# A change to a kernel

A Trainium2 kernel in raw Bass. Each change is traced through the code before it is run; then its result is given, and at the end why.

## The inputs

From the reference program:

~~~python
D_MODEL = 1024
BATCH = 1
SEQ = 512
DEPTH = 2
N_A_LAYERS = DEPTH // 2
N_B_LAYERS = DEPTH - N_A_LAYERS
MLSTM_HEADS = 8
MLSTM_QK_DIM = D_MODEL // 2 // MLSTM_HEADS
MLSTM_V_DIM = D_MODEL // MLSTM_HEADS
MLSTM_CHUNK = 64
MLSTM_SPLITS = [MLSTM_HEADS * MLSTM_QK_DIM, MLSTM_HEADS * MLSTM_QK_DIM, MLSTM_HEADS * MLSTM_V_DIM,
                MLSTM_HEADS * MLSTM_V_DIM, MLSTM_HEADS, MLSTM_HEADS]
MLSTM_IN = sum(MLSTM_SPLITS)
FOX_HEADS = 16
FOX_HEAD_DIM = D_MODEL // FOX_HEADS
FOX_BLOCK = 128
D_FF = 2816
CONV_WIDTH = 3
EPS = 1e-6
GRID_W = 64
CTX_LEN = 256
CHUNK = 128
A_GROUPS = 4
A_W = D_MODEL // 2
A_GROUP_DIM = A_W // A_GROUPS
B_HEAD_DIM = 64
B_W = D_MODEL // 2
B_HEADS = B_W // B_HEAD_DIM
WIN_H = 8
WIN_W = 16
MIX_IN = 2 * A_W + 3 * B_W
MIX_OUT = A_W + B_W
CONV_K = 31
CONV_W = D_MODEL
FFN = 4 * D_MODEL
N_EVEN = (DEPTH + 1) // 2
N_ODD = DEPTH // 2
NEG = -1e30
_drawn_inputs = setup_inputs
def setup_inputs(seed=0):
    out = dict(first_inputs(seed))
    for name, value in second_inputs(seed + 1).items():
        if name != "x":
            out[name + "_2"] = value
    return out
def setup_inputs(seed=0):
    import zlib
    import numpy as np
    out = dict(_drawn_inputs(seed))
    spreads = {}
    factors = {'ctx_2': 7.063,
     'c_ctx_2': 3.069,
     'norm_g_2': 3.366,
     'ln_v_g_2': 8.0,
     'b_sp_2': 7.914,
     'rpb_2': 64.0,
     'b_pw1_2': 35.934,
     'b_dw_2': 26.412,
     'ln_c_g_2': 41.724,
     'ln_c_b_2': 64.0,
     'b_pw2_2': 64.0}
    for name, (base, spread) in spreads.items():
        noise = np.random.default_rng([zlib.crc32(name.encode()), seed]).standard_normal(out[name].shape)
        drawn = base * np.exp(spread * noise) if base else spread * noise
        out[name] = __import__('jax').numpy.asarray(drawn.astype(out[name].dtype))
    for name, factor in factors.items():
        out[name] = (out[name] * factor).astype(out[name].dtype)
    return out
~~~

## The kernel

This version passes the check below. Parts that the changes do not touch are left out, as marked.

~~~python
from contextlib import ExitStack
import concourse.bass as bass
from concourse import mybir
ALU = mybir.AluOpType
ACT = mybir.ActivationFunctionType
AX = mybir.AxisListType
F32 = mybir.dt.float32
F32R = mybir.dt.float32r
P = 128
T = 512
TB = T // P
D = 1024
DT = D // P
# ... lines 14 to 18 left out
FF1 = 2816
FF1_T = FF1 // P
FF2 = 4096
SLOTS = 4
KC = 4
# ... lines 24 to 32 stand in the diff
    ("norm_mix_pre", 16), ("norm_mix_post", 16), ("norm_ffn_pre", 16), ("norm_ffn_post", 16),
    ("mlstm_norm", 8), ("kv_norm", 8), ("ffn_conv_w", 264), ("ffn_conv_b", 88), ("norm_g_2", 32),
    ("ln_v_g_2", 4), ("b_pw1_2", 16), ("w_dw_2", 248), ("b_dw_2", 8), ("ln_c_g_2", 8), ("ln_c_b_2", 8),
    ("b_pw2_2", 8), ("final_g_2", 8), ("b_mod_2", 96), ("c_2", 8), ("c_ctx_2", 8), ("b_sp_2", 4),
]
ROW = {}
_n = 0
for _name, _rows in VECTORS:
    ROW[_name] = _n
    _n += _rows
VROWS = _n
VBLOCKS = -(-VROWS // P)
def vector_dmas():
    found = []
    for name, count in VECTORS:
        n = 0
        while n < count:
            r = ROW[name] + n
# ... lines 51 to 96 left out
def build(nc, a, out, consts):
    plan, chunks = linear_plan()
    with ExitStack() as ctx:
        arena = ctx.enter_context(nc.sbuf_tensor("arena", [P, 212736 // 4], F32))
        origin = 16512
        def at(name, offset, shape, dt=F32):
            return nc.alloc_sbuf_tensor_at(name, shape, dt, offset=origin + offset)
        def sem(name):
            return ctx.enter_context(nc.semaphore(name))
        K = 1024
        HP = 64
        X = at("X", 0, [P, DT, T])
        Y = at("Y", 16 * K, [P, DT, T])
# ... lines 110 to 119 left out
        VT = at("VT", 184 * K + 512, [P, VBLOCKS * P])
        S = at("S", 188 * K, [P, 4, T])
# ... lines 122 to 133 left out
        ident = small("ident", [P, P])
        mask_ts = small("mask_ts", [P, P])
        mask_st = small("mask_st", [P, P])
        ones = small("ones", [P, P])
# ... lines 138 to 149 left out
        cs = small("cs", [P, 16])
# ... lines 151 to 185 left out
        ct = at("ct", 152 * K, [P, DT, CTX])
# ... lines 187 to 199 left out
        nL = [[at(f"nL{e}_{b}", where, [P, T]) for b, where in enumerate(places)]
              for e, places in enumerate(((188 * K, 190 * K, 192 * K, 194 * K), (196 * K, 198 * K, 200 * K, 173 * K)))]
        sel = at("sel", 112 * K, [P, 2, 16 * HP])
        even_sq = at("even_sq", 120 * K, [P, 2, T])
        even_sum = at("even_sum", 124 * K, [P, T])
# ... lines 205 to 214 stand in the diff
        hi_done = sem("hi_done")
        lo_done = sem("lo_done")
        chunk_used = sem("chunk_used")
        pair_read = [sem(f"pair_read{p}") for p in range(2)]
        h_ready = sem("h_ready")
# ... lines 220 to 244 left out
        chain_d = sem("chain_d")
# ... lines 246 to 267 left out
        ml = {k: sem(f"ml_{k}") for k in ("bc", "n1", "e", "s", "p", "num", "den", "ss", "z", "f", "y", "t")}
        fx = {k: sem(f"fx_{k}") for k in ("bc", "n0", "s", "m", "e", "p", "t", "pt", "o", "y")}
        na = {k: sem(f"na_{k}") for k in ("s", "m", "e", "p", "t", "pt", "o", "y")}
        (rp_dma, tb_t, tb_r, tb_b, sg_y, nv_t, nv_c, tb_e, ctx_dma, ct_t, ct_c, wsp_dma, sg_t, sg_w, sg_dg, sg_bc, sg_b, sg_v,
         sg_r, sg_n, sg_m, glu_a, cv_d, cv_s, cv_m, cv_t, cv_y, cv_w, cv_pe, cv_v, cv_a, cv_x, cv_h, fin_t, fin_m, fin_c) = [
# ... lines 273 to 278 stand in the diff
        vt = lambda name, t: VT[:, ROW[name] + t:ROW[name] + t + 1]
        def group_of(name, g):
            return plan[name]["group"] + g
        def wait_read(eng, name, g):
            n = group_of(name, g)
            eng.wait_ge(pair_read[n % 2], n // 2 + 1)
        def wait_all_read(eng, name):
            last = plan[name]["groups"] - 1
# ... lines 287 to 289 left out
        used_after = lambda name: 4 + 2 * group_of(name, plan[name]["groups"])
        WARM = {"post0": 8, "post1": 8, "mlp0": 8, "odd": 8, "mlp1": 8, "final": 4, "conf": 10}
        def keep_warm(pe, name):
            for _ in range(WARM.get(name, 0)):
                pe.matmul(M[:, 2, 0:GC], ident[:], VT[:, 0:GC], start=True, stop=True, skip_group_check=True)
        ident4 = ident[:].unsqueeze(1).to_broadcast([P, TB, P])
        def h_ready_wait(eng, name, t):
            eng.wait_ge(h_ready, READY[name] + t + 1)
        def fill_act(act, name, ready, shift, after, n=T, after_upper=None, tiles=range(DT)):
            if after:
                act.wait_ge(chunk_used, after)
            for t in tiles:
                if t == KC and after_upper:
                    act.wait_ge(chunk_used, after_upper)
                h_ready_wait(act, name, t)
                if shift:
                    ins = act.activation(H_hi[:, t, 0:n], S[:, t % 4, 0:n], ACT.Identity, bias=shift(t))
# ... lines 307 to 309 left out
        def fill_dve(dve, name, produce, shift, after, n=T, after_upper=None):
            def low(t):
                if t == KC and after_upper:
                    dve.wait_ge(chunk_used, after_upper)
                dve.wait_ge(h_hi, FILL[name] + t + 1)
                if shift:
                    ins = dve.scalar_tensor_tensor(H_lo[:, t, 0:n], S[:, t % 4, 0:n], shift(t), H_hi[:, t, 0:n],
                                                   ALU.add, ALU.subtract)
                else:
                    ins = dve.tensor_tensor(H_lo[:, t, 0:n], S[:, t % 4, 0:n], H_hi[:, t, 0:n], ALU.subtract)
                ins.then_inc(h_lo, 1)
            if after:
                dve.wait_ge(chunk_used, after)
# ... lines 323 to 347 left out
        def squared_banks(act, stage, name, p, g):
            for m in range(2):
# ... lines 350 to 352 left out
                act.activation(SQ[:, m:m + 1, :], G[:, 2 * p + m:2 * p + m + 1, :], ACT.Square).then_inc(n_sq, 1)
                one = act.activation(Y[:, 2 * g + m:2 * g + m + 1, :], G[:, 2 * p + m:2 * p + m + 1, :], ACT.Copy)
            one.then_inc(pair_read[p], 1)
# ... lines 356 to 365 left out
        def norm_act(act, name, src, ready, blocks=TB):
# ... lines 367 to 373 left out
            act.activation(root[:, 0:n], M[:, 0, 0:n], ACT.Ln, bias=eps[:, 0:1], scale=1.0 / D).then_inc(n_sd, 1)
            act.wait_ge(n_sd, i + 1)
            act.activation(root[:, 0:n], root[:, 0:n], ACT.Exp, scale=-0.5).then_inc(n_row, 1)
        def unscaled_act(act, name, source, weight, after):
            first = 8 * NORM[name]
            for t in range(DT):
                act.wait_ge(x_ready, RESIDS[source] + t + 1)
                act.wait_ge(n_ss, first + t - 1)
                act.activation(SQ[:, t % 2, :], X[:, t, :], ACT.Square).then_inc(n_sq, 1)
                if t == 0:
                    act.wait_ge(chunk_used, after)
                act.activation(H_hi[:, t, :], X[:, t, :], ACT.Copy, scale=weight(t)).then_inc(h_hi, 1)
# ... lines 386 to 397 left out
        def pre_dve(dve, name, src, gain, shift, after, blocks=TB):
# ... lines 399 to 402 left out
        def residual_dve(dve, name, gain, between=None):
# ... lines 404 to 408 left out
            for t in range(DT):
                if t >= 4:
                    dve.wait_ge(x_ready, b + t - 3)
                dve.scalar_tensor_tensor(S[:, t % 4, :], Y[:, t, :], gain(t), row, ALU.mult, ALU.mult).then_inc(r_t, 1)
# ... lines 413 to 417 left out
        def split_hi(act, chunk):
            j = chunk % SLOTS
            act.wait_ge(raw_landed[j], 32 * (chunk // SLOTS + 1))
            act.wait_ge(chunk_used, chunk + 1)
# ... lines 422 to 426 left out
        def group_steps(eng, name, split, evacuate, spare=None):
            for g in range(plan[name]["groups"]):
                n = group_of(name, g)
                last = name in LAST_BANKS and g == plan[name]["groups"] - 1
                for chunk in (2 * n + 4, 2 * n + 5):
                    if chunk < chunks and not (last and chunk % 2):
                        split(eng, chunk)
                    if spare:
                        spare(chunk % 2)
                    yield
                if evacuate:
                    if not last:
                        eng.wait_ge(chunk_used, 2 * n + 6)
                    evacuate(g // 2, n % 2, g)
                    yield
        def in_last(name, g):
            return name in LAST_BANKS and g == plan[name]["groups"] - 1
        def last_bank_wait(eng, name, g, m):
            if m == 0:
                eng.wait_ge(bank_done, LAST_BANKS[name])
            else:
                eng.wait_ge(chunk_used, 2 * group_of(name, g) + 6)
        def held(eng, name, split):
            split(eng, 2 * group_of(name, plan[name]["groups"] - 1) + 5)
        def groups(eng, name, split, evacuate, spare=None):
            finish(group_steps(eng, name, split, evacuate, spare))
# ... lines 453 to 460 left out
        def ffn1_act(act, layer):
# ... lines 462 to 464 left out
            for part in range(3):
                def up(i, p, g):
                    u = g + (base + FFN_FIRST[part])
                    act.wait_ge(hid_l, g + (base + FFN_FIRST[part]) + 1)
                    for h in range(2):
# ... lines 470 to 474 left out
                        act.activation(S[:, h, :], SQ[:, h, :], ACT.Identity, bias=VT[:, ds(t + cb, 1)],
                                       scale=VT[:, ds(t + (cw + 88), 1)]).then_inc(f_a, 1)
# ... lines 477 to 479 left out
                    act.activation(hid_hi[:, ds(g, 1), :], S[:, 3:4, :], ACT.Copy).then_inc(hid_h, 1)
# ... lines 481 to 492 left out
                def down(i, p, g):
                    act.activation(two(Y, g), G[:, 2 * p:2 * p + 2, :], ACT.Copy).then_inc(pair_read[p], 1)
                groups(act, f"f{layer}_down{part}", split_hi,
                       (down, None, squares_act(act, f"fpost{layer}", Y, f"f{layer}_down2"))[part])
        def ffn1_dve(dve, link, layer, spare=None):
            base = HIDDEN[f"f{layer}"]
            cw = ROW["ffn_conv_w"] + 132 * layer
            for part in range(3):
                def up(i, p, g):
                    u = g + (base + FFN_FIRST[part])
                    def tap(h, j):
                        w = VT[:, ds(g + (FFN_FIRST[part] + 22 * h + cw + 44 * j), 1)]
                        k = 2 - j
                        return dve.scalar_tensor_tensor(S[:, h, k:T], SQ[:, h, 0:T - k], w, S[:, h, k:T],
                                                        ALU.mult, ALU.add)
# ... lines 508 to 511 left out
                    dve.tensor_tensor(SQ[:, 0, :], G[:, 2 * p, :], root, ALU.mult).then_inc(f_u, 1)
                    dve.tensor_tensor(SQ[:, 1, :], G[:, 2 * p + 1, :], root, ALU.mult).then_inc(pair_read[p], 1)
                    dve.wait_ge(f_a, u * 2 + 1)
                    tap(0, 1).then_inc(f_d, 1)
                    dve.wait_ge(f_d, u * 4 + 1)
                    tap(0, 0).then_inc(f_d, 1)
                    dve.wait_ge(f_a, u * 2 + 2)
                    tap(1, 1).then_inc(f_d, 1)
                    dve.wait_ge(f_d, u * 4 + 3)
                    tap(1, 0).then_inc(f_d, 1)
# ... lines 522 to 529 left out
                def down(i, p, g):
                    y = two(Y, g)
                    wait_read(dve, f"f{layer}_down{part - 1}", g)
                    if in_last(f"f{layer}_down{part}", g):
                        for m in range(2):
                            last_bank_wait(dve, f"f{layer}_down{part}", g, m)
                            y = Y[:, 2 * g + m, :]
                            dve.tensor_tensor(y, G[:, 2 * p + m, :], y, ALU.add).then_inc(pair_read[p] if m else bank_sum, 1)
                        return
                    dve.tensor_tensor(y, G[:, 2 * p:2 * p + 2, :], y, ALU.add).then_inc(pair_read[p], 1)
# ... lines 540 to 550 left out
        MOD_UNITS = [(layer, block, quarter) for layer in range(2) for block in range(12) for quarter in range(4)]
        def mod_loads(pool, first, end):
            for n in range(first, end):
                layer, block, quarter = MOD_UNITS[n]
# ... lines 555 to 559 left out
        def modulation_steps(dve, link, layer):
            first = 48 * layer
            for n in range(first, first + 48):
                _, block, quarter = MOD_UNITS[n]
# ... lines 564 to 568 left out
                for i, (vec, acc) in enumerate(sums):
                    if i:
                        yield
                    for kk in range(2):
                        k = 2 * quarter + kk
                        w, c = mod_w[:, n % 2, kk, :], cs[:, vec + k:vec + k + 1]
                        if k == 0:
                            one = dve.tensor_scalar(acc[:, cols], w, c, None, ALU.mult)
                        else:
                            one = dve.scalar_tensor_tensor(acc[:, cols], w, c, acc[:, cols], ALU.mult, ALU.add)
                        if kk == 0 or i < len(sums) - 1:
                            link(one)
                    if i == len(sums) - 1:
                        one.then_inc(mod_used, 1)
# ... lines 583 to 589 left out
        def pool_mod(pool):
# ... lines 591 to 594 left out
            pool.wait_ge(chunk_used, used_after("f1_down2"))
# ... lines 596 to 659 left out
        def mlstm_pe(pe, linear, linear_units, gate_rows, from_h, squares_behind):
# ... lines 661 to 674 left out
            def score(h, s, bank, col):
                hs = slice(HP * (h % 2), HP * (h % 2) + HP)
                return pe.matmul(M[:, bank, col:col + T - s * P], mK[hs, h // 2, s * P:s * P + P],
                                 mQ[hs, h // 2, s * P:T], start=(col == 0), stop=True, skip_group_check=True)
            def values(h):
# ... lines 680 to 683 left out
                for b in range(TB):
                    for s in range(b + 1):
                        mm = pe.matmul(M[:, 2 + b // 2, (b % 2) * (P + 1):(b % 2 + 1) * (P + 1)],
                                       m_part(h, s)[:, (b - s) * P:(b - s) * P + P], mV[:, s, h, :],
                                       start=(b % 2 == 0 and s == 0), stop=(b % 2 == 1 and s == b),
                                       skip_group_check=True)
# ... lines 690 to 1166 left out
        def fox_dve(dve, link):
# ... lines 1168 to 1243 left out
            def mixed(t):
                dve.wait_ge(h_hi, FILL["fox"] + t + 1)
                dve.tensor_tensor(H_lo[:, t, :], Y[:, t, :], H_hi[:, t, :], ALU.subtract).then_inc(h_lo, 1)
# ... lines 1247 to 1302 left out
        def bias_rows_pe(pe):
            pe.wait_ge(rp_dma, 64)
            pe.transpose(M[:, 2, 0:120], rp[:], ident[0:120, 0:120]).then_inc(tb_t, 1)
        def bias_bank(u):
            return M[:, 1 + 2 * (u % 2), :]
        def bias_unit(pe, u):
# ... lines 1309 to 1312 left out
            for c in range(8):
                for a in range(2):
                    mm = pe.matmul(bias_bank(u)[HP * a:HP * a + HP, HP * c:HP * c + HP],
                                   sel[:, u // 2 % 2, HP * (8 * (u % 2) + c):HP * (8 * (u % 2) + c) + HP],
                                   rm[:, a, :, :].rearrange("p h r -> p (h r)"), start=(c == 0), stop=(c == 7),
                                   skip_group_check=True)
            mm.then_inc(tb_b, 1)
        def bias_rows_act(act):
            act.wait_ge(tb_t, 1)
            t = M[:, 2, 0:120].rearrange("p (h r) -> p h r", r=15)
            for r in range(8):
                rs = slice(32 * (r % 4), 32 * (r % 4) + 32)
                act.activation(rm[rs, r // 4], t[rs, :, 7 - r:15 - r], ACT.Copy).then_inc(tb_r, 1)
# ... lines 1326 to 1345 left out
        def gating_stats(dve, link):
# ... lines 1347 to 1350 left out
            for j in range(16):
                one = dve.bn_stats(bn_parts[:, j, :], g_tm[:, j // 4, (j % 4) * P:(j % 4) * P + P])
            link(one)
            for j in range(16):
                one = dve.bn_aggr(bn[:, j, :], bn_parts[:, j, :])
            one.then_inc(sg_v, 1)
        def gating_centred(dve, link):
            dve.wait_ge(sg_r, 2)
            for j in range(16):
                v = g_tm[:, j // 4, (j % 4) * P:(j % 4) * P + P]
                one = dve.tensor_scalar(v, v, bn[:, j, 0:1], bn[:, j, 1:2], ALU.subtract, ALU.mult)
            one.then_inc(sg_n, 1)
        def gating_products(dve, link):
            dve.wait_ge(sg_b, 1)
            for g in range(4):
# ... lines 1366 to 1370 left out
                dve.tensor_tensor(Y[:, g, :], S[:, 2 + g % 2, :], Y[:, g, :], ALU.mult).then_inc(sg_y, 1)
# ... lines 1372 to 1376 left out
        NEAR_KEYS = ((0, 192), (64, 320), (192, 448), (320, 512))
        NEAR_BIAS = ((0, 192), (192, 448), (192, 448), (448, 640))
# ... lines 1379 to 1388 left out
        def near_pe(pe, linear, linear_units, from_h, squares_behind):
            even = from_h("even")
            def scores(n):
# ... lines 1392 to 1401 left out
                first, end = NEAR_KEYS[b]
                for e in range(2):
                    hs = slice(HP * e, HP * e + HP)
                    pe.matmul(near_scores(n, e)[:, NEAR_CTX[b]:NEAR_CTX[b] + CTX], nQ[hs, q, b * P:b * P + P], cK[hs, q, :], start=True,
                              stop=False, skip_group_check=True)
                for e in range(2):
                    hs = slice(HP * e, HP * e + HP)
# ... lines 1409 to 1411 left out
            def turn(n, e):
# ... lines 1413 to 1416 left out
                for s in range(4):
                    col = (s + 2 * (b == 0)) % 4 * P
# ... lines 1419 to 1445 left out
            for g in range(2):
                wait_read(pe, "n_v", g)
                for b in range(TB):
                    for m in range(2):
                        col = GC * (b % 2) + P * m
# ... lines 1451 to 1493 left out
        def near_act(act):
            def evacuations(name):
                g = int(name[3])
                def out(i, p, _):
                    for m in range(2):
                        if name[2] == "q":
                            one = act.activation(nQ[:, 2 * g + m, :].rearrange("p (q r c) -> p q r c", q=4, r=8),
                                                 G[:, 2 * p + m, :].rearrange("p (r q c) -> p q r c", q=4, r=8),
                                                 ACT.Copy, scale=0.125)
                        else:
                            one = act.activation(nK[:, 2 * g + m, :].rearrange("p (u r c) -> p u r c", u=8, r=8),
                                                 G[:, 2 * p + m, :].rearrange("p (r u c) -> p u r c", u=8, r=8),
                                                 ACT.Copy)
                    one.then_inc(pair_read[p], 1)
                return group_steps(act, name, split_hi, out)
            def values_out(i, p, g):
                for m in range(2):
# ... lines 1511 to 1513 left out
                    one = act.activation(dst[:, 7], src[:, 0], ACT.Copy)
                one.then_inc(pair_read[p], 1)
# ... lines 1516 to 1521 left out
            def turned(n, e):
# ... lines 1523 to 1528 left out
            def mixed(t):
# ... lines 1530 to 1533 left out
                act.activation(H_hi[:, t, :], Y[:, t, :], ACT.Copy).then_inc(h_hi, 1)
# ... lines 1535 to 1543 left out
            act.activation(bn[:, :, 1:2], bn[:, :, 1:2], ACT.Ln, bias=eps[:, 0:1]).then_inc(sg_r, 1)
            act.wait_ge(sg_r, 1)
            act.activation(bn[:, :, 1:2], bn[:, :, 1:2], ACT.Exp, scale=-0.5).then_inc(sg_r, 1)
# ... lines 1547 to 1557 left out
            for n in range(NEAR_STEPS):
# ... lines 1559 to 1567 left out
                if n == 8:
                    finish(work)
                    act.wait_ge(chunk_used, used_after("n_k1"))
# ... lines 1571 to 1578 left out
        def near_dve(dve, link):
# ... lines 1580 to 1589 left out
            def logits(n, e):
                q, b = n // TB, n % TB
                ctx_cols, local = slice(NEAR_CTX[b], NEAR_CTX[b] + CTX), slice(*NEAR_LOCAL[b])
                bias = tbias[:, 2 * q + e].rearrange("p u k -> p (u k)")[:, NEAR_BIAS[b][0]:NEAR_BIAS[b][1]]
# ... lines 1594 to 1612 left out
            def mixed(t):
                dve.wait_ge(h_hi, FILL["mix"] + t + 1)
                dve.tensor_tensor(H_lo[:, t, :], Y[:, t, :], H_hi[:, t, :], ALU.subtract).then_inc(h_lo, 1)
# ... lines 1616 to 1640 left out
        def add_to_x(dve, link, name, mod, first, behind=None, spare=None, norm=None):
            def evacuate(i, p, g):
                if behind:
                    wait_read(dve, behind, g)
                for m in range(2):
# ... lines 1646 to 1648 left out
                    one = dve.scalar_tensor_tensor(x, G[:, 2 * p + m:2 * p + m + 1, :], mod[:, ds(g * 2 + (m + first), 1)],
                                                   x, ALU.mult, ALU.add)
                    if m == 0 and in_last(name, g):
                        one.then_inc(bank_sum, 1)
                one.then_inc(pair_read[p], 1)
# ... lines 1654 to 1656 left out
        def ffn2_act(act, layer, then):
            for part in range(4):
                base = HIDDEN[f"s{layer}"] + 4 * part
                def up(i, p, g):
                    act.wait_ge(hid_l, g + (base + 1))
                    act.activation(S[:, 0:2, :], G[:, 2 * p:2 * p + 2, :], ACT.Relu).then_inc(pair_read[p], 1)
                    act.wait_ge(f_m, g + (base + 1))
                    act.activation(two(hid_hi, g), S[:, 2:4, :], ACT.Copy).then_inc(hid_h, 1)
                groups(act, f"s{layer}_up{part}", split_hi, up)
# ... lines 1666 to 1669 left out
                groups(act, f"s{layer}_down{part}", split_hi,
                       squares_act(act, then, X, f"s{layer}_down3") if part == 3 else None)
        def ffn2_dve(dve, link, layer):
# ... lines 1673 to 1675 left out
            for part in range(4):
# ... lines 1677 to 1681 left out
                    dve.tensor_tensor(two(hid_lo, g), S[:, 2:4, :], two(hid_hi, g), ALU.subtract).then_inc(hid_l, 1)
                groups(dve, f"s{layer}_up{part}", split_lo, up, spare)
                if layer == 0 and part == 3:
                    finish(modulation)
                    mod_first(dve, link, 1)
# ... lines 1687 to 1692 stand in the diff
                next(keys)
            squares_behind("fpost1")(3, 1)
            finish(keys)
            bias_rows_pe(pe)
            vals = linear_units("c_v", H_hi, H_lo, "T", need=from_h("ctx"), n=CTX)
            for _ in range(3):
# ... lines 1699 to 1704 left out
            pe.matmul(M[:, 0, :], ones[:], even_sum[:], start=True, stop=True).then_inc(n_ss, 1)
# ... lines 1706 to 1709 left out
            def ffn2(layer, then):
                for part in range(4):
# ... lines 1712 to 1715 left out
                                        behind=squares_behind(then) if part == 3 else None)
                    if layer == 0 and part == 3:
                        mod_sums(pe, 1)
                        next(down)
                        next(down)
# ... lines 1721 to 1750 stand in the diff
            ffn2(1, "final")
            for t in range(DT):
                pe.wait_ge(fin_t, t + 1)
                if t >= 4:
                    pe.wait_ge(fin_c, t - 3)
                for b in range(TB):
                    mm = pe.transpose(G[:, t % 4, b * P:b * P + P], S[:, t % 4, b * P:b * P + P], ident[:])
                mm.then_inc(fin_m, 1)
        def second_act(act):
            def keys_out(i, p, g):
                act.activation(two(cK, g), G[:, 2 * p:2 * p + 2, 0:CTX], ACT.Copy).then_inc(pair_read[p], 1)
            def values_out(i, p, g):
                act.activation(cV[:, :, ds(g * GC, GC)], G[:, 2 * p, :].rearrange("p (b n) -> p b n", b=2),
# ... lines 1764 to 1770 left out
            keys = group_steps(act, "c_k", split_hi, keys_out)
# ... lines 1772 to 1777 left out
            values = group_steps(act, "c_v", split_hi, values_out)
# ... lines 1779 to 1787 left out
            act.wait_ge(chunk_used, used_after("c_v"))
            for t in range(DT):
                fill_act(act, "even", None, lambda t: mods[0][:, t:t + 1], None, T, None, (t,))
                if t < 6:
                    bias_act(act, 4 + t)
            finish(values)
            near_act(act)
            groups(act, "n_out", split_hi, squares_act(act, "mlp0", X, "n_out"))
# ... lines 1796 to 1801 stand in the diff
            fill_act(act, "odd", None, lambda t: mods[1][:, t:t + 1], used_after("s0_up3"))
            held(act, "s0_down3", split_hi)
            def glu(i, p, g):
                act.wait_ge(pair_read[p], first_use("p_1", g))
# ... lines 1806 to 1819 stand in the diff
                act.wait_ge(cv_t, t + 1)
                act.activation(Y[:, t, :], S[:, t % 4, :], ACT.Silu, bias=vt("ln_c_b_2", t)).then_inc(cv_y, 1)
                if t:
                    split_one(act, t - 1)
            split_one(act, 7)
            act.preload_act_table_set(LN_EXP)
            groups(act, "p_2", split_hi, squares_act(act, "mlp1", X, "p_2"))
            norm_act(act, "mlp1", None, None)
            act.wait_ge(mod_ok, 4)
            fill_act(act, "mlp1", None, lambda t: mods[1][:, 24 + t:25 + t], used_after("p_2"))
            held(act, "p_2", split_hi)
            ffn2_act(act, 1, "final")
            norm_act(act, "final", None, None)
            for t in range(DT):
                act.wait_ge(fin_m, t + 1)
                act.activation(x_tm[:, :, t * P:t * P + P], G[:, t % 4, :].rearrange("p (b n) -> p b n", b=4),
                               ACT.Copy).then_inc(fin_c, 1)
        def split_one(act, t):
            act.wait_ge(cv_y, t + 1)
            act.activation(H_hi[:, t, :], Y[:, t, :], ACT.Copy).then_inc(h_hi, 1)
        tokens_out = lambda p: G[:, 2 * p:2 * p + 2, :].rearrange("p a (b n) -> p (a b) n", b=2)
        def plain(act, name, dst, src=None, func=ACT.Copy, scale=1.0, then=None):
            def evacuate(i, p, g):
# ... lines 1843 to 1845 left out
                s = src(p) if src else G[:, 2 * p:2 * p + 2, :]
                act.activation(dst(g), s, func, scale=scale).then_inc(pair_read[p], 1)
                if then:
                    then(i, p, g)
            groups(act, name, split_hi, evacuate)
        def second_dve(dve, link):
            lows = group_steps(dve, "c_v", split_lo, None)
# ... lines 1853 to 1856 left out
            pre_dve(dve, "even", X, lambda t: gain1[:, t:t + 1], lambda t: mods[0][:, t:t + 1], used_after("c_v"))
            finish(lows)
            for name in ("n_u", "n_g"):
                groups(dve, name, split_lo, None)
            near_dve(dve, link)
            add_to_x(dve, link, "n_out", mods[0], 16, norm="mlp0")
            pre_dve(dve, "mlp0", X, lambda t: gain2[:, t:t + 1], lambda t: mods[0][:, 24 + t:25 + t],
                    used_after("n_out"))
# ... lines 1865 to 1884 stand in the diff
                dve.scalar_tensor_tensor(yp[:, p:p + 1, PAD:PAD + T], G[:, 2 * p:2 * p + 1, :],
                                         VT[:, ds(g + ROW["b_pw1_2"], 1)], S[:, p:p + 1, :], ALU.add,
                                         ALU.mult).then_inc(pair_read[p], 1)
# ... lines 1888 to 1910 stand in the diff
                                         ALU.add).then_inc(cv_m, 1)
            dve.wait_ge(mod_ok, 4)
            for t in range(DT):
                one = dve.tensor_scalar(X[:, t, :], X[:, t, :], gb[:, t:t + 1], None, ALU.add)
            link(one)
            row = norm_dve(dve, "conf")
            def low(t):
                dve.wait_ge(h_hi, FILL["conf"] + t + 1)
                dve.tensor_tensor(H_lo[:, t, :], Y[:, t, :], H_hi[:, t, :], ALU.subtract).then_inc(h_lo, 1)
            for t in range(DT):
                if t >= 4:
                    dve.wait_ge(cv_y, t - 3)
                dve.scalar_tensor_tensor(S[:, t % 4, :], Y[:, t, :], vt("ln_c_g_2", t), row, ALU.mult,
                                         ALU.mult).then_inc(cv_t, 1)
                if t >= 2:
                    low(t - 2)
            low(6)
            low(7)
            add_to_x(dve, link, "p_2", mods[1], 16, norm="mlp1")
            pre_dve(dve, "mlp1", X, lambda t: gain2[:, t:t + 1], lambda t: mods[1][:, 24 + t:25 + t], used_after("p_2"))
# ... lines 1931 to 1933 left out
            for t in range(DT):
                if t >= 4:
                    dve.wait_ge(fin_m, t - 3)
                dve.scalar_tensor_tensor(S[:, t % 4, :], X[:, t, :], vt("final_g_2", t), row, ALU.mult,
# ... lines 1938 to 1946 left out
        def _(sp):
# ... lines 1948 to 1990 left out
            def ffn1(layer):
                for part, n in enumerate(FFN_TILES):
# ... lines 1993 to 2003 left out
        @block.gpsimd
        def _(pool):
            pool.memset(v_rows[:], 0.0).then_inc(setup_p, 1)
            pool.memset(ones[:], 1.0).then_inc(chunk_used, 4)
# ... lines 2008 to 2029 stand in the diff
                st = plan[name]
                for g in range(st["groups"]):
                    gg = group_of(name, g)
                    p = gg % 2
                    if first_use(name, g):
                        pe.wait_ge(pair_read[p], first_use(name, g))
                    for j in range(2):
# ... lines 2037 to 2041 left out
                        if mode == "F":
                            apart = j == 1 and in_last(name, g)
                            for step in range(2 * nk):
# ... lines 2045 to 2048 left out
                                ms = slice(m * P, m * P + P)
                                for q, (lw, rh) in enumerate(((wh, hi), (wh, lo), (wl, hi))):
                                    mm = pe.matmul(G[:, 2 * p + m, 0:n], lw[:, k, ms], rh[:, t, 0:n],
                                                   start=(t == 0 and q == 0),
                                                   stop=(t == st["ktiles"] - 1 and q == 2),
                                                   skip_group_check=True)
# ... lines 2055 to 2058 left out
                        else:
                            for b in range(n // P):
                                bs = slice(b * P, b * P + P)
                                for k in range(nk):
# ... lines 2063 to 2065 left out
                                    for q, (lh, rw) in enumerate(((hi, wh), (lo, wh), (hi, wl))):
                                        mm = pe.matmul(G[:, 2 * p + b // 2, (b % 2) * GC:(b % 2) * GC + GC],
# ... lines 2068 to 2070 left out
                                                       skip_group_check=True)
                                if b == 1 and n > CTX:
                                    yield
                        mm.then_inc(chunk_used, 1)
# ... lines 2075 to 2085 left out
            def squares_behind(name):
                first = 8 * NORM[name]
                def behind(g, p):
# ... lines 2089 to 2093 left out
                    for m in range(2):
                        pe.wait_ge(n_sq, first + 7 + m)
                        pe.matmul(M[:, 0, :], ones[:], SQ[:, m, :], start=False, stop=(m == 1),
                                  skip_group_check=True).then_inc(n_ss, 1)
# ... lines 2098 to 2135 left out
            pe.transpose(G[:, 0, 0:P], v_rows[:, 0, :], ident[:]).then_inc(setup_t, 1)
            for t in range(4):
                x_turn(t)
            pe.wait_ge(chunk_used, 4)
# ... lines 2140 to 2144 left out
            pe.matmul(M[:, 0, :], ones[:], SA[:, 0, :], start=True, stop=True).then_inc(n_ss, 1)
            for r in range(1, VBLOCKS):
                bank, col = 1 + 2 * ((r - 1) // 4), (r - 1) % 4 * P
# ... lines 2148 to 2197 left out
        def _(act):
            act.dma_start(ident[:], consts["ident"]).then_inc(i_dma, 16)
# ... lines 2200 to 2204 left out
            act.activation(VT[:, 0:P], G[:, 0, 0:P], ACT.Copy).then_inc(setup_c, 1)
            act.wait_ge(setup_c, 1)
            for t in range(DT):
                act.wait_ge(x_ready, t + 1)
                act.activation(H_hi[:, t, :], X[:, t, :], ACT.Copy, scale=vt("norm_mix_pre", t)).then_inc(h_hi, 1)
# ... lines 2210 to 2220 left out
            act.activation(log_row, M[:, 0, :], ACT.Ln, bias=eps[:, 0:1], scale=1.0 / D).then_inc(n_sd, 1)
            act.wait_ge(n_sd, NORM["pre0"] + 1)
            act.activation(root, log_row, ACT.Exp, scale=-0.5).then_inc(n_row, 1)
            act.wait_ge(setup_t, 2)
            act.activation(VT[:, P:5 * P], M[:, 1, :], ACT.Copy)
            act.activation(VT[:, 5 * P:VBLOCKS * P], M[:, 3, 0:(VBLOCKS - 5) * P], ACT.Copy).then_inc(setup_c, 1)
            act.wait_ge(setup_c, 2)
            act.activation(cs[:], VT[:, ROW["c_2"]:ROW["c_2"] + 16], ACT.Exp, scale=-1.0).then_inc(cs_ready, 1)
# ... lines 2229 to 2243 left out
            def kv_values_out(i, p, g):
                act.wait_ge(root_c, 1)
                for b in range(TB):
                    one = act.activation(xV[:, b, g * GC:g * GC + GC], tokens_out(p)[:, b], ACT.Copy,
                                         scale=root_T[:, b:b + 1])
                one.then_inc(pair_read[p], 1)
# ... lines 2250 to 2264 left out
        def _(dve):
# ... lines 2266 to 2342 left out
def finish(steps):
    for _ in steps:
        pass
class Chain:
# ... lines 2347 to 2352 left out
    def post(self, ins):
        ins.then_inc(self.semaphore, 1)
        self.n += 1
    def wait(self, behind):
        self.engine.wait_ge(self.semaphore, self.n - behind)
# ... lines 2358 to 2394 left out
~~~

## The check

Each version is built for the chip and then run in the instruction-level simulator with its race detector on. The run must end, and the outputs must be finite and agree with the reference within bounds. A version can fail by a data race, a semaphore race, a deadlock, NaN or inf, wrong values, a read of memory that it has not written, or a refusal by the build. The simulator fills memory that was never written with NaN and refuses most reads of bytes that still belong to an earlier tile. The race detector takes semaphore waits and drains, with what follows from them, as order. Queue order serves between TensorE's matmuls and transposes, except in the row-tile case below; on another engine it does not order a compute instruction's write after an earlier compute instruction's read, whatever the distance. It also counts as data races, when nothing orders them, two engines on one PSUM bank and 32-partition quadrant, reads included; two matmuls from different row tiles of one tiling mode into one bank and quadrant; and two Pool instructions in which different Q7 cores both read or both write the same 16 partitions, the cores being counted from each operand's start partition. A wait on an engine's compute instruction covers its earlier compute instructions. Most reads of SBUF or PSUM bytes last written under another tensor's name are refused, padding included.

## Change 1, to the kernel above

~~~diff
--- before.py
+++ after.py
@@ -24,9 +24,10 @@
 GC = 256
 CONV_K = 31
 PAD = CONV_K // 2
-PE_TAPS = 14
-HALF_TAPS = PE_TAPS // 2
+COPIES, COPY_TAPS = 4, 4
+PE_TAPS = COPIES * COPY_TAPS
 V_TAPS = CONV_K - PE_TAPS
+QP = P // COPIES
 def ds(a, n):
     return bass.ds(a, n)
 VECTORS = [
@@ -205,10 +206,10 @@
         rp = at("rp", 136 * K, [120, P])
         rm = at("rm", 137 * K, [P, 2, 8, 8])
         yp = at("yp", 112 * K, [P, 2, T + 2 * PAD])
-        tap_diag = at("tap_diag", 117 * K, [P, 2, PE_TAPS, HP])
-        yp_turned = at("yp_turned", 125 * K, [P, 2, T + 2 * PAD])
-        taps_turned = at("taps_turned", 130 * K, [P, 8 * HALF_TAPS])
-        half_ident = at("half_ident", 131 * K, [P, HP])
+        yp_turned = [at(f"yp_turned{d}", 117 * K + 4608 * (d - 1), [P, 2, T + 2 * PAD]) for d in range(1, COPIES)]
+        tap_diag = at("tap_diag", 131 * K, [P, 2, PE_TAPS, QP])
+        taps_turned = at("taps_turned", 169 * K, [P, COPIES - 1, 8 * COPY_TAPS])
+        quarter_ident = at("quarter_ident", 170 * K, [P, QP])
         G = ctx.enter_context(nc.psum_tensor("G", [P, 4, 512], F32))
         M = ctx.enter_context(nc.psum_tensor("M", [P, 4, 512], F32))
         raw_landed = [sem(f"raw_landed{i}") for i in range(SLOTS)]
@@ -273,6 +274,8 @@
             sem(k) for k in ("rp_dma tb_t tb_r tb_b sg_y nv_t nv_c tb_e ctx_dma ct_t ct_c wsp_dma sg_t sg_w sg_dg sg_bc sg_b "
                              "sg_v sg_r sg_n sg_m glu_a cv_d cv_s cv_m cv_t cv_y cv_w cv_pe cv_v cv_a cv_x cv_h fin_t fin_m "
                              "fin_c").split()]
+        cv_i = sem("cv_i")
+        cv_r = [sem(f"cv_r{p}") for p in range(2)]
         TOKENS = [(hid_l, 1), (cv_pe, 2), (cv_d, 2)]
         done = sem("done")
         block = ctx.enter_context(nc.Block())
@@ -1687,6 +1690,8 @@
                 add_to_x(dve, link, f"s{layer}_down{part}", mods[layer], 40,
                          f"s{layer}_down{part - 1}" if part else ("n_out", "p_2")[layer], spare,
                          ("odd", "final")[layer] if part == 3 else None)
+        def quarter(r):
+            return slice(QP * (r % COPIES), QP * (r % COPIES) + QP)
         def second_pe(pe, linear, linear_units, norm, from_h, squares_behind):
             keys = linear_units("c_k", H_hi, H_lo, need=from_h("ctx"), n=CTX)
             for _ in range(3):
@@ -1721,30 +1726,33 @@
                         mod_columns(pe, 1)
                     finish(down)
             ffn2(0, "odd")
+            def channel_sum(t):
+                pe.wait_ge(cv_d, t + 3)
+                return pe.matmul(G[:, 0, :], ones[:], Y[:, t, :], start=(t == 0), stop=(t == 7), skip_group_check=True)
             def taps(g, p):
                 if g == 1:
                     pe.wait_ge(mod_ok, 4)
-                pe.wait_ge(cv_w, 2 * g + 2)
+                if g == DT - 1:
+                    wait_read(pe, "p_1", DT - 2)
+                    for t in range(DT - 2):
+                        channel_sum(t)
+                pe.wait_ge(cv_w, g + 1)
                 wait_read(pe, "p_1", g)
-                pe.wait_ge(cv_x, 2 * g + 4)
-                pe.wait_ge(cv_d, g + 1)
-                low, high = slice(0, HP), slice(HP, P)
-                for j in range(HALF_TAPS):
-                    here, there = V_TAPS + j, V_TAPS + HALF_TAPS + j
-                    for hs, bank in ((low, 2 * p), (high, 2 * p + 1)):
-                        pe.matmul(M[hs, bank, :], tap_diag[hs, p, j, :], yp[hs, p, here:here + T], start=(j == 0),
-                                  stop=(j == HALF_TAPS - 1), skip_group_check=True)
-                    for hs, other, bank in ((low, high, 2 * p), (high, low, 2 * p + 1)):
-                        mm = pe.matmul(M[other, bank, :], tap_diag[hs, p, HALF_TAPS + j, :],
-                                       yp_turned[hs, p, there:there + T], start=(j == 0), stop=(j == HALF_TAPS - 1),
-                                       skip_group_check=True)
+                pe.wait_ge(cv_x, 2 * g + 2)
+                pe.wait_ge(cv_r[p], 64 * (g // 2 + 1))
+                pe.wait_ge(cv_d, g + 2)
+                for j in range(COPY_TAPS):
+                    for d in range(COPIES):
+                        source = yp_turned[d - 1] if d else yp
+                        tap = V_TAPS + COPY_TAPS * d + j
+                        for r in range(COPIES):
+                            rs, cs = quarter(r), quarter(r + d)
+                            mm = pe.matmul(M[cs, r, :], tap_diag[rs, p, COPY_TAPS * d + j, :], source[rs, p, tap:tap + T],
+                                           start=(j == 0), stop=(j == COPY_TAPS - 1), skip_group_check=True)
                 mm.then_inc(cv_pe, 1)
             linear("p_1", H_hi, H_lo, need=from_h("odd"), behind=taps)
-            wait_read(pe, "p_1", DT - 2)
-            for t in range(DT):
-                pe.wait_ge(cv_d, t + 3)
-                mm = pe.matmul(G[:, 0, :], ones[:], Y[:, t, :], start=(t == 0), stop=(t == 7))
-            mm.then_inc(cv_s, 1)
+            channel_sum(DT - 2)
+            channel_sum(DT - 1).then_inc(cv_s, 1)
             norm("conf")
             keep_warm(pe, "conf")
             linear("p_2", H_hi, H_lo, need=from_h("conf"), behind=squares_behind("mlp1"))
@@ -1796,6 +1804,13 @@
             norm_act(act, "mlp0", None, None)
             fill_act(act, "mlp0", None, lambda t: mods[0][:, 24 + t:25 + t], used_after("n_out"))
             held(act, "n_out", split_hi)
+            for r in range(COPIES):
+                act.activation(quarter_ident[quarter(r), :], ident[quarter(r), quarter(r)], ACT.Copy).then_inc(cv_h, 1)
+                for d in range(1, COPIES):
+                    first = ROW["w_dw_2"] + 8 * (V_TAPS + COPY_TAPS * d)
+                    act.activation(taps_turned[quarter(r), d - 1, :], VT[quarter(r + d), first:first + 8 * COPY_TAPS],
+                                   ACT.Copy).then_inc(cv_h, 1)
+            act.wait_ge(cv_h, 16)
             ffn2_act(act, 0, "odd")
             norm_act(act, "odd", None, None)
             act.wait_ge(mod_ok, 3)
@@ -1806,14 +1821,28 @@
                 act.activation(S[:, p, :], G[:, 2 * p + 1, :], ACT.Sigmoid,
                                bias=VT[:, ds(g + (ROW["b_pw1_2"] + 8), 1)]).then_inc(glu_a, 1)
                 wait_read(act, "p_1", g)
+                act.activation(Y[:, g, :], yp[:, p, 0:T], ACT.Identity, bias=vt("b_dw_2", g),
+                               scale=vt("w_dw_2", g)).then_inc(cv_i, 1)
+                for d, parts in ((1, ((0, 96, 32), (96, P, 0))), (3, ((32, P, 0), (0, 32, 96)))):
+                    for first, end, source in parts:
+                        act.dma_start(yp_turned[d - 1][first:end, p, PAD:PAD + T],
+                                      yp[source:source + end - first, p, PAD:PAD + T]).then_inc(cv_r[p], 16)
+                for to, hs in ((slice(HP, P), slice(0, HP)), (slice(0, HP), slice(HP, P))):
+                    act.activation(yp_turned[1][to, p, PAD:PAD + T], yp[hs, p, PAD:PAD + T], ACT.Copy).then_inc(cv_x, 1)
+            def diagonals(g, p):
                 act.wait_ge(cv_pe, g + 1)
-                for to, hs in ((slice(HP, P), slice(0, HP)), (slice(0, HP), slice(HP, P))):
-                    act.activation(yp_turned[to, p, PAD:PAD + T], yp[hs, p, PAD:PAD + T], ACT.Copy).then_inc(cv_x, 1)
-            turned_taps = ROW["w_dw_2"] + 8 * (V_TAPS + HALF_TAPS)
-            for to, hs in ((slice(HP, P), slice(0, HP)), (slice(0, HP), slice(HP, P))):
-                act.activation(taps_turned[to, :], VT[hs, turned_taps:turned_taps + 8 * HALF_TAPS],
-                               ACT.Copy).then_inc(cv_x, 1)
-            groups(act, "p_1", split_hi, glu)
+                for d in range(COPIES):
+                    for j in range(COPY_TAPS):
+                        col = ROW["w_dw_2"] + 8 * (V_TAPS + j) + g
+                        w = taps_turned[:, d - 1, 8 * j + g:8 * j + g + 1] if d else VT[:, col:col + 1]
+                        one = act.activation(tap_diag[:, p, COPY_TAPS * d + j, :], quarter_ident[:], ACT.Copy, scale=w)
+                one.then_inc(cv_w, 1)
+            steps = group_steps(act, "p_1", split_hi, glu)
+            for g in range(DT):
+                diagonals(g, g % 2)
+                for _ in range(3):
+                    next(steps)
+            finish(steps)
             act.preload_act_table_set(LN_EXP)
             norm_act(act, "conf", Y, lambda t: act.wait_ge(cv_m, t + 1))
             for t in range(DT):
@@ -1865,20 +1894,25 @@
             held(dve, "n_out", split_lo)
             ffn2_dve(dve, link, 0)
             dve.wait_ge(chunk_used, used_after("s0_down3"))
-            dve.memset(yp_turned[:], 0.0)
-            link(dve.memset(yp[:], 0.0))
+            for tile in yp_turned + [yp]:
+                dve.memset(tile[:, :, 0:PAD], 0.0)
+                one = dve.memset(tile[:, :, PAD + T:], 0.0)
+            link(one)
             dve.wait_ge(mod_ok, 3)
             pre_dve(dve, "odd", X, lambda t: gain1[:, t:t + 1], lambda t: mods[1][:, t:t + 1], used_after("s0_up3"))
             held(dve, "s0_down3", split_lo)
             mod_rest(dve, link, 1)
-            def total_low(g, p):
-                dve.wait_ge(cv_pe, g + 3)
+            def total(g, r):
+                if r:
+                    dve.wait_ge(cv_a, 3 * g + r)
+                else:
+                    dve.wait_ge(cv_pe, g + 3)
                 y = Y[:, g, :]
-                dve.tensor_tensor(y, y, M[:, 2 * p, :], ALU.add).then_inc(cv_a, 1)
-            def total_high(g, p):
-                dve.wait_ge(cv_a, g + 1)
-                y = Y[:, g, :]
-                dve.tensor_tensor(y, y, M[:, 2 * p + 1, :], ALU.add).then_inc(cv_d, 1)
+                one = dve.tensor_tensor(y, y, M[:, r, :], ALU.add)
+                if r == COPIES - 1:
+                    one.then_inc(cv_d, 1)
+                else:
+                    one.then_inc(cv_a, 1)
             def glu(i, p, g):
                 dve.wait_ge(glu_a, g + 1)
                 dve.wait_ge(cv_pe, g + 1)
@@ -1888,23 +1922,25 @@
                 wait_read(dve, "p_1", g)
                 y, other = Y[:, ds(g, 1), :], S[:, 2:3, :]
                 tap = lambda j: VT[:, ds(g + (ROW["w_dw_2"] + 8 * j), 1)]
-                link.post(dve.tensor_scalar(y, yp[:, p:p + 1, 0:T], tap(0), VT[:, ds(g + ROW["b_dw_2"], 1)],
-                                            ALU.mult, ALU.add))
-                link.post(dve.tensor_scalar(other, yp[:, p:p + 1, 1:1 + T], tap(1), None, ALU.mult))
-                for j in range(2, V_TAPS):
+                link(dve.tensor_scalar(other, yp[:, p:p + 1, 1:1 + T], tap(1), None, ALU.mult))
+                link.post(dve.scalar_tensor_tensor(other, yp[:, p:p + 1, 3:3 + T], tap(3), other, ALU.mult, ALU.add))
+                dve.wait_ge(cv_i, g + 1)
+                for n, j in enumerate([2] + [j ^ 1 for j in range(4, V_TAPS - 1)] + [V_TAPS - 1]):
                     acc = other if j % 2 else y
-                    link.wait(1)
+                    if n:
+                        link.wait(1)
                     link.post(dve.scalar_tensor_tensor(acc, yp[:, p:p + 1, j:j + T], tap(j), acc, ALU.mult, ALU.add))
                 link.wait(0)
                 if g:
-                    total_low(g - 1, 1 - p)
+                    total(g - 1, 0)
                 dve.tensor_tensor(y, y, other, ALU.add).then_inc(cv_v, 1)
                 if g:
-                    total_high(g - 1, 1 - p)
+                    for r in range(1, COPIES):
+                        total(g - 1, r)
                 dve.wait_ge(cv_v, g + 1)
             groups(dve, "p_1", split_lo, glu)
-            total_low(DT - 1, 1)
-            total_high(DT - 1, 1)
+            for r in range(COPIES):
+                total(DT - 1, r)
             dve.wait_ge(cv_s, 1)
             for t in range(DT):
                 dve.scalar_tensor_tensor(Y[:, t, :], G[:, 0, :], -1.0 / D, Y[:, t, :], ALU.mult,
@@ -2008,22 +2044,6 @@
             pool.memset(eps[:], EPS).then_inc(lo_done, 4)
             pool.memset(gate_w[0][0][:], 0.0).then_inc(setup_p, 1)
             pool_mod(pool)
-            pool.wait_ge(chunk_used, used_after("s0_down3"))
-            taps = VT[:, ROW["w_dw_2"]:ROW["w_dw_2"] + 8 * CONV_K].rearrange("p (j t) -> p j t", t=8)
-            turned = taps_turned[:].rearrange("p (j t) -> p j t", t=8)
-            pool.tensor_tensor(half_ident[:], ident[:, 0:HP], ident[:, HP:P], ALU.add).then_inc(cv_h, 1)
-            pool.wait_ge(cv_h, 1)
-            pool.wait_ge(cv_x, 2)
-            each = half_ident[:].unsqueeze(1).to_broadcast([P, HALF_TAPS, HP])
-            for t in range(DT):
-                p = t % 2
-                pool.wait_ge(cv_pe, t + 1)
-                pool.tensor_tensor(tap_diag[:, p, 0:HALF_TAPS], each,
-                                   taps[:, V_TAPS:V_TAPS + HALF_TAPS, t:t + 1].to_broadcast([P, HALF_TAPS, HP]),
-                                   ALU.mult).then_inc(cv_w, 1)
-                pool.tensor_tensor(tap_diag[:, p, HALF_TAPS:PE_TAPS], each,
-                                   turned[:, :, t:t + 1].to_broadcast([P, HALF_TAPS, HP]),
-                                   ALU.mult).then_inc(cv_w, 1)
         @block.tensor
         def _(pe):
             def linear_units(name, hi, lo, mode="F", need=None, n=T, behind=None, every=2):
~~~

### Trace

1. Hunks in order.
 - Constants: COPIES=4, COPY_TAPS=4, so PE_TAPS 14→16, V_TAPS 17→15, QP=32.
 - Tensors: three `yp_turned` tiles from 117K at a 4608-byte pitch, `tap_diag` at 131K, `taps_turned` at 169K, `quarter_ident` at 170K.
 - Semaphores: `cv_i` and `cv_r[0..1]` are new.
 - `quarter(r)` is a helper.
 - PE: `taps` uses 32x32 tiles and all four banks of M, and `channel_sum` moves partly into `taps(7)`, in G bank 0.
 - ACT: builds `quarter_ident` and `taps_turned` (`cv_h`), then per group starts Y, issues four DMAs, makes two copies and builds the diagonals.
 - DVE: pad memsets, `total(g, r)`, a reordered tap loop.
 - Pool: diagonal builder removed.

2. Space. One tile is 2*(512+30)*4 = 4336 bytes, under 4608. The third ends at 119808+9216+4336 = 133360, below 131K = 134144. `tap_diag` is 2*16*32*4 = 4096 bytes and ends at 135K, below `rp` at 136K. What else lives at 169K and 170K is in left-out lines, so that point stays undecided.

3. Rotation: do the copies carry the right channels? The matmul reads rows `quarter(r)` and writes `quarter(r + d)`, so copy d at quarter r needs channels of quarter r+d. For d=1, `(0, 96, 32), (96, P, 0)` puts yp[32:128] in rows 0:96 and yp[0:32] in 96:128, which fits. For d=3, rows 32:128 get yp[0:96] and rows 0:32 get yp[96:128], which is (r+3)%4. For d=2 the halves swap. `taps_turned` reads `VT[quarter(r + d), ...]`, the same rotation. Taps are 15+4d+j, from 15 to 30; the last slice ends at 30+512 = 542, the tile's width.

4. PSUM groups. Row tile r always writes bank r, so two row tiles never share a bank. In bank r, d selects quadrant r+d, and the start at j=0 clears that quadrant only, since the PSUM page of the Trainium skill has the zero region as bank x written quadrants. The four banks summed give every d. M is now single-buffered: `pe.wait_ge(cv_d, g + 2)` at g=1 needs 3, the two tokens plus total(0,3). At g=7 it needs 9, total(6,3). That holds.

5. `mod_ok` 4 is still awaited only at g==1, yet taps(0) now writes banks 2 and 3. Could modulation still be reading them? `mod_rest(dve, link, 1)` precedes the p_1 groups on DVE, and taps(0) has `wait_read(pe, "p_1", g)`, met by a later DVE instruction, which covers earlier ones. The body of `mod_rest` is left out; as a DVE routine it is covered.

6. Semaphore counts. `cv_h`: 4*(1+3) = 16, matching the wait. `cv_w`: one per group, wait g+1; `cv_x`: two per group, wait 2g+2, the two setup increments having gone. `cv_r[p]`: four DMAs of 16 make 64, and g=2 waits 128. Can batch g=2 reach the semaphore before taps(0)'s wait has passed? ACT issues it after `wait_read`, met by a DVE instruction behind `dve.wait_ge(cv_pe, g + 1)` = 3, two tokens plus taps(0). Ordered. The same chain protects the old yp_turned[p] from overwriting.

7. Diagonals. Group 0 needs `cv_pe` 1 and group 1 needs 2, both given by tokens; group 2 needs 3, which is taps(0), the last reader of that half. Each group of `group_steps` yields three times, so `for _ in range(3)` takes one group and no later diagonal is reached before glu(g). No cycle appears. `quarter_ident` is read after the `cv_h` wait, and every column of `tap_diag` is written before `cv_w`.

8. Unwritten data: `yp` and its copies get both 15-column pads from DVE memsets, and the middle from DVE, the DMAs or ACT. PE waits on `pair_read`, `cv_r` and `cv_x`. ACT's read `yp[:, p, 0:T]` comes after `wait_read`. Closed.

9. `channel_sum`. Before t=0..5 in taps(7), `wait_read(pe, "p_1", DT - 2)` shows that G bank 0 was read. t=5 waits `cv_d` 8, total(5). After taps(7), t=6 needs 9 and t=7 needs 10, which the last `total` loop gives. Group 7 uses pair 1, so bank 0 is free.

10. `total`: r=1 waits 3g+1, r=3 waits 3g+3, with three `cv_a` increments per g. total(0,0) waits `cv_pe` 3. Each in-place add waits for the one before.

11. The DVE tap loop. The list is `[2] + [j ^ 1 for j in range(4, V_TAPS - 1)] + [V_TAPS - 1]` with V_TAPS 15. range(4, 14) gives 5,4,7,6,9,8,11,10,13,12, so the order is 2,5,4,7,6,9,8,11,10,13,12,14. With taps 0 (ACT), 1 and 3 this covers 0 to 14 once, so the arithmetic is right.

12. Does `link.wait(1)` serve in that order? `wait` asks for `self.n - behind`, leaving the most recent post uncovered. Let tap 3 be post k; then tap 2 is k+1. Tap 5 (other) waits k, its tap 3: good. Tap 5 is k+2; tap 4 (y) waits k+1, its tap 2: good. In the middle, tap 9 follows 6 and waits for 7, on the same accumulator: good.

13. The end: tap 13 writes `other`, tap 12 writes `y`, tap 14 is even and also works on `y`. Between the posts of 12 and 14 stands only `link.wait(1)`, which reaches tap 13's post. So tap 14 reads and writes y straight after tap 12 with no wait on it. In the old order 14 came behind 13 or so in strict alternation, and one post's slack was enough; the swap of pairs followed by a lone even tap puts two even taps side by side.

14. Does anything else order them? No drain, no other semaphore and no intervening DVE instruction stands there; `link.wait(0)` comes only after the loop. The VectorE page of the Trainium skill warns that the pipeline drain does not make a same-engine read after write safe, the writer's tail being seen stale. This is met in glu(0), on every group and every schedule.

15. Weighing. Matmul tiling, rotations, counts and DMA ordering close. The certain fault is the unordered pair tap 12 → tap 14 on Y[:, g, :] on DVE. The unseen neighbours of 169K and 170K are only possible faults. The forecast is a data race reported on Y in the first p_1 group.

Verdict before the run: it fails with a data race (chance of passing: 6 in 100).

### Result

The version failed with a data race.

~~~text
RaceCondition: Single-core race (core 0)
READ(Y_50) without proper synchronization with prior op WRITE(Y_50) which is DVE instruction #2217, but this READ is only synchronized with DVE instructions through #2216.
Prior Instruction I-22559 : DVE TensorScalarPtr wait:S[chain_d]>=388 out=[dt.float32@Y_50_set:[[4096, 128], [1, 512]]] in=[dt.float32@yp_149_set+12:[[1084, 128], [1, 512]], dt.float32@VT_61_set+580:[[896, 128], [1, 1]], dt.float32@Y_50_set:[[4096, 128], [1, 512]]] op0=AluOpType.mult reverse0=False op1=AluOpType.add reverse1=False apply_transpose=False is_tensor_scalar_addr=False is_scalar_tensor_tensor=True is_tensor_tensor_scan=False negate_second_output=False  update:S[chain_d]++1
Current Instruction I-22561 : DVE TensorScalarPtr wait:S[chain_d]>=389 out=[dt.float32@Y_50_set:[[4096, 128], [1, 512]]] in=[dt.float32@yp_149_set+14:[[1084, 128], [1, 512]], dt.float32@VT_61_set+596:[[896, 128], [1, 1]], dt.float32@Y_50_set:[[4096, 128], [1, 512]]] op0=AluOpType.mult reverse0=False op1=AluOpType.add reverse1=False apply_transpose=False is_tensor_scalar_addr=False is_scalar_tensor_tensor=True is_tensor_tensor_scan=False negate_second_output=False  update:S[chain_d]++1
~~~

## Trying a fix

Step 13 found this fault. I-22559, DVE #2217, is tap 12 (`yp_149_set+12`) and posts 390; I-22561, tap 14 (`+14`), waits for only 389, tap 13's post, so it is covered through #2216. The last tap has to wait with nothing left behind.

~~~diff
--- before.py
+++ after.py
@@ -1929,5 +1929,5 @@
                     acc = other if j % 2 else y
                     if n:
-                        link.wait(1)
+                        link.wait(0 if j == V_TAPS - 1 else 1)
                     link.post(dve.scalar_tensor_tensor(acc, yp[:, p:p + 1, j:j + T], tap(j), acc, ALU.mult, ALU.add))
                 link.wait(0)
~~~

Tap 14 now waits for the latest post, tap 12's, and every other tap already waits for the previous one on its accumulator. The number of posts is unchanged and the wait is on work queued before it, so neither a shifted count nor a deadlock arises. The remaining risk is a fault hidden by the first: likely neighbours of `taps_turned` and `quarter_ident` at 169K and 170K, or an unseen reader of M. The printed counts close, which favours a pass. Chance of passing: 73 in 100.

The patched version passed the check.

The run confirms that the one changed wait ends the reported race and hides no second fault from this check; the patched version was not run on a chip. The patch cures the fault: it puts tap 12's write before tap 14's read and leaves every other wait as it was. Another place is tap 3: moved into the loop after tap 2, ascending order would alternate to the end, but tap 3 would then queue behind the `cv_i` wait. The doubt about neighbours at 169K and 170K was a guess at left-out lines.

## Why change 1 failed

The checker's rule decides the case: DVE queue order alone orders no read after a write, so one post of slack serves only while `acc = other if j % 2 else y` alternates. The passing kernel ran taps 2 to 16 in ascending order, which kept the parity alternating.

On a chip: the VectorE page says the drain does not make same-engine read-after-write safe, but its stale cases are a following `[P,1]` operand and a tile's tail. Tap 14 streams the same 512 columns from the start; whether it reads stale data is not settled there, and was not run.

The trace in hindsight. Steps 13 and 14 decided the case, and both hold: the first found the pair of taps, the second placed it in group 0.

Step 2 left 169K and 170K undecided, and step 5 rested on the left-out body of `mod_rest`. The patched version keeps both places and changes only the tap wait, so the check finds no fault in either. It likewise keeps the tiling, rotations and semaphore counts of steps 3 to 10.

To carry over. When operations alternating between two accumulators are reordered, list the new order to its end and check that a wait with one post of slack still covers the previous write of the same accumulator, above all where a leftover operation breaks the alternation.
